# A change to a kernel

A Trainium2 kernel in raw Bass. Each change is traced through the code before it is run; then its result is given, and at the end why.

## The inputs

From the reference program:

~~~python
D_MODEL = 1024
BATCH = 1
SEQ = 512
DEPTH = 2
CTX_LEN = 256
GRID_W = 64
MIX_W = D_MODEL
FOURIER_W = MIX_W // 4
FOURIER_GROUPS = 4
FOURIER_GD = FOURIER_W // FOURIER_GROUPS
POOL_W = MIX_W // 4
POOL_WINDOWS = (2, 4, 8, 16)
POOL_GD = POOL_W // len(POOL_WINDOWS)
ATTN_W = MIX_W - FOURIER_W - POOL_W
QK_DIM = 64
V_DIM = 2 * QK_DIM
N_HEADS = ATTN_W // V_DIM
QK_W = N_HEADS * 2 * QK_DIM
Q_BLOCK = 128
ROPE_THETA = 10000.0
EPS = 1e-6
A_OFF = 0
B_OFF = A_OFF + FOURIER_W
Q_OFF = B_OFF + POOL_W
K_OFF = Q_OFF + QK_W
V_OFF = K_OFF + QK_W
G_OFF = V_OFF + ATTN_W
IN_W = G_OFF + MIX_W
HEAD_DIM = 128
RET_HEADS = D_MODEL // (2 * HEAD_DIM)
RET_DK = HEAD_DIM
RET_DV = HEAD_DIM
HGRN_HEADS = D_MODEL // (2 * HEAD_DIM)
HGRN_DK = HEAD_DIM
HGRN_DV = HEAD_DIM
RET_WIDTH = RET_HEADS * RET_DV
HGRN_WIDTH = HGRN_HEADS * HGRN_DV
MIX_WIDTH = RET_WIDTH + HGRN_WIDTH
RET_QK_W = RET_HEADS * RET_DK
HGRN_QK_W = HGRN_HEADS * HGRN_DK
IN_COLS = sum(SPLIT_SIZES)
D_FF = 2816
def setup_inputs(seed=0):
    out = dict(first_inputs(seed))
    for name, value in second_inputs(seed + 1).items():
        if name != "x":
            out[name + "_2"] = value
    return out
def setup_inputs(seed=0):
    import zlib
    import numpy as np
    out = dict(_drawn_inputs(seed))
    spreads = {}
    factors = {'norm_g': 3.99,
     'qk_norm_g': 8.0,
     'lam_vecs': 4.487,
     'subln_g': 7.383,
     'ret_norm_w_2': 26.189,
     'hgrn_norm_w_2': 27.146,
     'hgrn_lb_logits_2': 8.0,
     'norm1_w_2': 6.784,
     'norm2_w_2': 7.677,
     'ada_b_2': 3.791,
     'conv_b_2': 47.022,
     'final_norm_w_2': 7.33}
    for name, (base, spread) in spreads.items():
        noise = np.random.default_rng([zlib.crc32(name.encode()), seed]).standard_normal(out[name].shape)
        drawn = base * np.exp(spread * noise) if base else spread * noise
        out[name] = jnp.asarray(drawn.astype(out[name].dtype))
    for name, factor in factors.items():
        out[name] = (out[name] * factor).astype(out[name].dtype)
    return out
~~~

## The kernel

This version passes the check below. Parts that the changes do not touch are left out, as marked.

~~~python
import math
from collections import namedtuple
import numpy as np
import concourse.bass as bass
from concourse import mybir
F32 = mybir.dt.float32
F32R = mybir.dt.float32r
BF16 = mybir.dt.bfloat16
I32 = mybir.dt.int32
ALU = mybir.AluOpType
ACT = mybir.ActivationFunctionType
AX = mybir.AxisListType.X
P = 128
D = 1024
KT = D // P
TX = 512
TC = 256
TA = TX + TC
# ... lines 19 to 22 left out
FF = 2816
FFH = FF // P // 2
BLOCK = 32
# ... lines 26 to 35 stand in the diff
VALUE_AT = (0, 1, 2, 3, 5, 8, 11, 14)
GATE_AT = (4, 6, 7, 9, 10, 12, 16, 17)
# ... lines 38 to 40 left out
VECTORS = (("c", 8), ("c_ctx", 8), ("norm_g", 16), ("b_mod", 48), ("pool_scale", 4), ("subln_g", 2), ("qk_norm_g", 4),
           ("ret_norm_w_2", 8), ("hgrn_norm_w_2", 8), ("hgrn_lb_logits_2", 8), ("norm1_w_2", 16), ("norm2_w_2", 16),
           ("final_norm_w_2", 8), ("ada_b_2", 96), ("conv_b_2", 44), ("conv_w_2", 132))
def vector_places():
    at, places = 0, {}
    for name, n in VECTORS:
        places[name] = at
# ... lines 48 to 50 left out
def lay_out(inputs):
    a = {name: np.ascontiguousarray(value) for name, value in inputs.items()}
    laid = {name: a[name] for name in ("lam_vecs", "w_in", "w_out", "w_in_2", "w_out_2", "w_gate_2", "w_val_2", "w_down_2")}
    tokens = np.concatenate([a["x"][0], a["ctx"][0]], 0)
# ... lines 55 to 72 left out
def tables():
# ... lines 74 to 77 left out
    half = np.kron(np.eye(2), np.ones((QK, QK)))
# ... lines 79 to 86 left out
    rows = TX // GRID_W
# ... lines 88 to 100 left out
        half = c[:, :length // 2, :length // 2 + 1]
# ... lines 102 to 123 left out
    for half in LEVELS:
        mask = (k_ // (2 * half) == q_ // (2 * half)) & (k_ // half % 2 == 0)
        masks.append(mask.reshape(P, -1, 2 * half)[:, :, half:].reshape(P, -1))
    out["level_masks"] = np.concatenate(masks, 1).astype(np.int32)
# ... lines 128 to 137 stand in the diff
    vector_step scalar_step
    eps_set conditions_ready lam_dots lam_exp lam_ready
    first_mod_product first_mod_copied first_mod_turned norm_gain_ready
# ... lines 141 to 161 left out
QUERIES = (TA // P, TX // P)
OUTS = (2, 1)
SPAN = (TA, TX)
def unit(l, h, q):
    return l * HEADS * QUERIES[0] + h * QUERIES[l] + q
class Kernel:
    def __init__(self, nc, dram):
# ... lines 169 to 176 stand in the diff
        self.vector_steps = self.scalar_steps = 0
        self.col, self.columns = VECTOR_PLACES
# ... lines 179 to 183 left out
    def place(self, name, shape, dt=F32, at=None):
        size = 4
        for n in shape[1:]:
            size *= n
        t = self.nc.alloc_sbuf_tensor_at(name, shape, dt, offset=self.top if at is None else at)
        if at is None:
            self.top += (size + 31) // 32 * 32
        return t
    def place_shared(self):
        self.top = 16640
        self.xT = self.place("xT", [P, KT, TA])
        self.squares = self.place("squares", [P, 5, P])
        self.ident, self.ones, self.ones_half, self.dft_c, self.dft_ns = (self.squares[:, k, :] for k in range(5))
# ... lines 197 to 203 stand in the diff
        self.roots = self.place("inverse_roots", [P, 48])
        self.ssq = self.place("summed_squares", [P, TA])
        self.lower = self.top
        self.ps = self.nc.alloc_psum_tensor("ps", [P, 8, 512], F32)
    def place_first(self):
# ... lines 209 to 215 stand in the diff
                      [self.place(f"w_hi_first{j}", [P, D], F32R) for j in (0, 1)],
                      [self.place(f"w_lo_first{j}", [P, D], F32R, at=raw + 4096 * j) for j in range(3)])]
        self.rope = self.place("rope", [P, 2, TX])
        self.wblk = self.place("group_weights", [P, 2, 2, 2, P])
        self.norm_gain = self.place("norm_gain", [P, 2, 2, 8])
# ... lines 221 to 228 stand in the diff
        self.pool_mean = self.place("pool_mean", [P, 2, TA], at=spare + 12 * width)
        self.inv_count = self.place("inv_count", [P, 2, TX], at=spare + 12 * width + 6144)
        scratch = self.top
        self.a_q = [self.place(f"a_q{m}", [P, TA], F32R) for m in (0, 1)]
# ... lines 233 to 240 stand in the diff
        self.dft_x = self.place("dft_x", [P, 2, 2, FX], at=scratch)
        self.f_pair = self.place("f_paired", [P, 2, TA], at=scratch + 8192)
        self.f_edge = self.place("f_edge", [P, 2, 2, 2], at=scratch + 8192 + 6144)
        self.dft_ctx = self.place("dft_ctx", [P, 2, 1, FC], at=scratch + 16384)
        self.f_tok = self.place("f_tok", [P, TA // P, 2, P], at=scratch + 20480)
        self.lam_products = self.place("lam_products", [P, 2, 2, QK], at=self.top)
        self.head_sq = [self.place(f"head_sq{j}", [P, TA]) for j in (0, 1)]
        self.conditions = self.place("conditions", [P, 2, D])
# ... lines 249 to 252 left out
        self.mod_places = [self.place_mods("in", room + 16 * 3072, 1, self.conditions),
                           self.place_mods("out", low + 40960, 1, self.conditions)]
# ... lines 255 to 301 left out
        for tag, at in (("mixer", gates), ("ffn", gates + 16384)):
# ... lines 303 to 308 left out
    def modulation(self, l, first, n=1):
# ... lines 310 to 312 left out
    def column(self, name, k=0, n=1):
        return self.cols[:, self.col[name] + k:self.col[name] + k + n]
    def weight_tile(self, name, l, n, first=0, k=KT):
        return self.dram[name][l].rearrange("(k p) n -> p k n", p=P)[:, first:first + k, n * P:(n + 1) * P]
    def plan_tiles(self):
        self.tiles, self.stage_tiles, s = [], {}, self.sem
        only_x = lambda j: [(j, 0, TX)]
        rows = lambda pair: [[x[:, q, :] for q in range(x.shape[1])] for x in pair]
# ... lines 321 to 326 left out
        for l in (0, 1):
            bank = 1
            for n in (*range(TILE_Q), *heads, *range(TILE_G, TILE_G + KT)):
                parts = []
# ... lines 331 to 334 left out
            for n in range(8):
                parts = [((1 if l else 2) * (n % 2) + p, *cut) for p, cut in enumerate(LENGTHS[l])]
# ... lines 337 to 367 left out
        self.buffers, self.landed, self.load_after, self.round_after, self.split_after = [], [], [], [], []
        self.split, splits, at = [], [0, 0], {}
# ... lines 370 to 403 left out
        first, skips = {"in2": (0, (10, 20)), "out2": (1, ()), "ffn": (0, (20, 21))}[stage[0]]
# ... lines 405 to 408 left out
    def plan_chunks(self):
        self.chunks, self.chunks_done = {}, {}
        done, turns, landed, last = 0, {}, [0, 0], {}
# ... lines 412 to 456 left out
def load_tile(k, u):
    t, sync = k.tiles[u], k.nc.sync
    if k.load_after[u]:
        sync.wait_ge(*k.load_after[u])
    sync.dma_start(k.buffers[u][0].rearrange("p (k n) -> p k n", k=t.k), t.source).then_inc(k.landed[u][0], 16)
def round_tile(k, u):
    raw, hi, _ = k.buffers[u]
# ... lines 464 to 483 left out
def sum_features(k, out, values, ones, start=True, stop=True):
    for b in range(0, P, BLOCK):
        last = k.nc.tensor.matmul(out[b:b + BLOCK, :], values[:, b:b + BLOCK], ones, start=start, stop=stop)
    return last
def multiply_rows(k, u, p, rows, ready=None, after=None, spent=None):
    t, tensor = k.tiles[u], k.nc.tensor
    _, hi, lo = k.buffers[u]
    bank, first, count = t.parts[p]
    if rows[0] == 0:
        tensor.wait_ge(*k.split[u])
        if k.bank_free[u][p]:
            tensor.wait_ge(*k.bank_free[u][p])
    for q in rows:
        if ready:
            ready(q)
        cut = slice(q * P, (q + 1) * P)
        for n, (w, x) in enumerate(((hi, t.pair[0]), (hi, t.pair[1]), (lo, t.pair[0]))):
            last = tensor.matmul(k.ps[:, bank, 0:count], w[:, cut], x[q][:, first:first + count],
                                 start=(q == 0 and n == 0), stop=(q == t.k - 1 and n == 2))
        if q == t.k - 1:
            last.then_inc(k.part_done[u][p][0], 1)
        elif spent:
            last.then_inc(spent, 1)
        if after:
            after(q)
def multiply_part(k, u, p, ready=None, after=None):
    t, tensor = k.tiles[u], k.nc.tensor
    _, hi, lo = k.buffers[u]
    bank, first, count = t.parts[p]
# ... lines 513 to 530 left out
def multiply_tile(k, u, ready=None, after=None):
    for p in range(len(k.tiles[u].parts)):
        multiply_part(k, u, p, ready, after)
def multiply_staggered(k, u, lags, ready):
    for step in range(KT + lags[-1]):
        for n, lag in enumerate(lags):
            if 0 <= step - lag < KT:
                for p in range(len(k.tiles[u + n].parts)):
                    multiply_rows(k, u + n, p, (step - lag,), ready)
def linear_sync(k, stage, first=0):
# ... lines 541 to 557 left out
def early_tensor(k, call):
    s, tensor, own = k.sem, k.nc.tensor, k.stage_tiles[early_stage(call)]
    rows, biases = early(call)
    def ready(q):
        tensor.wait_ge(s.early_low, rows + q + 1)
    lags = EARLY_LAGS[call]
    for step in range(KT + lags[-1]):
# ... lines 565 to 580 left out
        last = tensor.matmul(k.ps[:, 2, 4 + n:5 + n], k.bias_sums[:, n, :], k.ones[:, 0:1], start=True, stop=True)
    last.then_inc(s.bias_summed, 1)
def early_ready(k, call):
    def ready(q):
# ... lines 585 to 587 left out
    s, scalar, (rows, _), (gain, _) = k.sem, k.nc.scalar, early(call), early_segment(k, call)
# ... lines 589 to 595 left out
    s, vector, rows = k.sem, k.nc.vector, early(call)[0]
# ... lines 597 to 601 left out
    s, vector, rows, (gain, _) = k.sem, k.nc.vector, early(call)[0], early_segment(k, call)
# ... lines 603 to 606 left out
    s, scalar, u, (_, shift) = k.sem, k.nc.scalar, k.stage_tiles[early_stage(call)][n], early_segment(k, call)
    at = early(call)[1] + n
# ... lines 609 to 613 left out
        last = scalar.activation(k.bias_products[n % 2][:, cut], k.buffers[u][0][:, cut], ACT.Copy, scale=shift[:, q:q + 1])
    last.then_inc(s.bias_product, 1)
def bias_vector(k, call, n):
    s, vector = k.sem, k.nc.vector
    vector.wait_ge(s.bias_product, early(call)[1] + n + 1)
    products = k.bias_products[n % 2]
# ... lines 620 to 622 left out
def early_norm_scalar(k, call, stage):
    s, scalar, (rows, biases), (_, shift) = k.sem, k.nc.scalar, early(call), early_segment(k, call)
# ... lines 625 to 645 left out
    scalar.activation(k.ssq[:, X_], spread_roots(k, TX), ACT.Copy).then_inc(s.early_moved, 1)
    scalar.wait_ge(s.bias_summed, biases // 3 + 1)
    scalar.activation(k.early_bias, k.ps[:, 2, 4:7], ACT.Copy).then_inc(s.bias_ready, 1)
    round_tile(k, own[5])
def early_norm_vector(k, call):
    s, vector, (rows, biases), (gain, shift) = k.sem, k.nc.vector, early(call), early_segment(k, call)
# ... lines 652 to 688 left out
def linear_gpsimd(k, stage, then, first=0, also=None):
# ... lines 690 to 700 left out
def linear_tensor(k, stage, ready=None, call=None):
    own, first = k.stage_tiles[stage], 0 if call is None else 3
# ... lines 703 to 739 left out
def load_chunks(k, stage, i):
    for c in k.chunks.get((stage, i), ()):
        if c.free:
            k.nc.gpsimd.wait_ge(k.sem.mod_done, c.free)
        k.nc.gpsimd.dma_start(k.mod_places[c.place][1][c.buffer][:, :], c.source).then_inc(c.landed[0], 16)
# ... lines 745 to 747 left out
def sum_chunk(k, c):
    vector, (conditions, w, products) = k.nc.vector, k.mod_places[c.place]
    vector.wait_ge(k.sem.condition_ready, c.conditions)
    vector.wait_ge(*c.landed)
    for n, (v, out, bias) in enumerate(c.outs):
        if c.done + n:
            vector.wait_ge(k.sem.mod_done, c.done + n)
        vector.tensor_tensor_reduce(out=products[:, :], in0=w[c.buffer][:, :], in1=conditions[:, v, :], scale=1.0,
                                    scalar=bias, op0=ALU.mult, op1=ALU.add, accum_out=out).then_inc(k.sem.mod_done, 1)
def load_condition(k, place, v, which):
    k.nc.sync.dma_start(k.mod_places[place][0][:, v, :], k.dram["conditions"][which:which + 1, :].broadcast_to(
        [P, D])).then_inc(k.sem.condition_landed, 16)
def scalar_load_condition(k, place, v, which, done=0):
    if done:
        k.nc.scalar.wait_ge(k.sem.mod_done, done)
    k.nc.scalar.dma_start(k.mod_places[place][0][:, v, :], k.dram["conditions"][which:which + 1, :].broadcast_to(
        [P, D])).then_inc(k.sem.condition_landed, 16)
def silu_conditions(k, place, earlier, rows):
    k.nc.scalar.wait_ge(k.sem.condition_landed, 16 * (earlier + len(rows)))
    for v in rows:
        row = k.mod_places[place][0][:, v, :]
        k.nc.scalar.activation(row, row, ACT.Silu).then_inc(k.sem.condition_ready, 1)
# ... lines 770 to 816 left out
        last = tensor.transpose(spread_roots(k, t)[:, q * P:(q + 1) * P], over, k.ident)
    last.then_inc(s.norm_spread, 1)
def norm_ready(k, call):
    def ready(q):
# ... lines 821 to 830 left out
def norm_root(k, call, t):
    scalar = k.nc.scalar
    scalar.activation(k.small[:, 60:61], k.eps[:, 0:1], ACT.Sqrt)
    scalar.wait_ge(k.sem.norm_summed, norms_before(call) + 1)
    at = 0
    for part in norm_sums(k, call):
        n = part.shape[1]
        last = scalar.activation(k.roots[:, at:at + n], part, ACT.Sqrt, bias=k.eps[:, 0:1], scale=1.0 / D)
        at += n
    last.then_inc(k.sem.norm_rooted, 1)
def first_rows_vector(k):
# ... lines 842 to 844 left out
    def scale(q):
        if q % 4 == 0:
            first_mod_vector(k, q // 4)
        if q >= 3:
            vector.wait_ge(s.h_low_v, 2 * (q - 2))
        for first, count, gain, _ in segments:
            cut = slice(first, first + count)
            vector.scalar_tensor_tensor(k.norm_tmp[q % 3][:, cut], k.xT[:, q, cut], gain[:, q:q + 1], rstd[:, cut],
                                        ALU.mult, ALU.mult).then_inc(s.normed, 1)
    def rest(q):
        for n, (first, count, _, shift) in enumerate(segments):
            cut = slice(first, first + count)
            vector.wait_ge(s.normed, 2 * q + n + 1)
            vector.wait_ge(s.h_high, 2 * q + n + 1)
            vector.scalar_tensor_tensor(k.h_lo[:, q, cut], k.norm_tmp[q % 3][:, cut], shift[:, q:q + 1],
                                        k.h_hi[:, q, cut].bitcast(F32), ALU.add, ALU.subtract).then_inc(s.h_low_v, 1)
    scale(0)
    scale(1)
    rest(0)
    scale(2)
    for q in range(3, KT):
        scale(q)
        rest(q - 2)
    rest(KT - 2)
# ... lines 869 to 888 stand in the diff
    return ready
def later_sums_tensor(k, squares, start, stop):
    tensor = k.nc.tensor
    for q in range(4):
        last = sum_features(k, k.ps[:, 4 + q, 0:1], squares[:, q * P:(q + 1) * P], k.ones[:, 0:1], start, stop)
# ... lines 894 to 898 left out
        last = tensor.transpose(k.ps[:, 4, q * P:(q + 1) * P], k.roots[:, q:q + 1].broadcast_to([P, P]), k.ident)
    last.then_inc(s.norm_spread, 1)
def later_rows_vector(k):
    s, vector, (_, _, gain, shift) = k.sem, k.nc.vector, first_norm_segments(k, 1)[0]
# ... lines 903 to 917 left out
    x, (bank, _, count) = k.xT[:, KT - 1, C_], k.tiles[u].parts[1]
# ... lines 919 to 923 left out
def later_rows_scalar(k):
    s, scalar, (_, _, _, shift) = k.sem, k.nc.scalar, first_norm_segments(k, 1)[0]
# ... lines 926 to 932 left out
def later_rows_ready(k):
    def ready(q):
        k.nc.tensor.wait_ge(k.sem.h_low_v, 16 + q + 1)
    return ready
# ... lines 937 to 954 left out
def context_scalar(k, step):
    s, scalar, (_, _, _, shift) = k.sem, k.nc.scalar, first_norm_segments(k, 1)[1]
    if step == CONTEXT_ROOTED:
        scalar.wait_ge(s.norm_summed, 3)
        scalar.activation(k.roots[:, 4:6], k.ps[:, 6, 0:2], ACT.Sqrt, bias=k.eps[:, 0:1], scale=1.0 / D).then_inc(
            s.norm_rooted, 1)
    if step in CONTEXT_ROWS:
        at = 2 * (step - CONTEXT_ROWS[0])
# ... lines 963 to 966 left out
def context_vector(k, step):
    s, vector, (_, _, gain, shift) = k.sem, k.nc.vector, first_norm_segments(k, 1)[1]
# ... lines 969 to 971 left out
    if step in CONTEXT_ROWS:
        at = 2 * (step - CONTEXT_ROWS[0])
# ... lines 974 to 984 left out
def norm_vector(k, call, t, segments, tmp, h, pair):
# ... lines 986 to 989 left out
    def scale(q):
        if q >= 3:
            vector.wait_ge(s.h_high, rows_before(call) + q - 2)
            vector.wait_ge(s.modulated, q - 2)
        vector.tensor_tensor(tmp[q % 3][:, 0:t], k.xT[:, q, 0:t], rstd, ALU.mult).then_inc(s.normed, 1)
# ... lines 995 to 1001 left out
        for first, count, gain, shift in segments:
# ... lines 1003 to 1008 left out
    def rest(q):
        if q % 3 == 0:
            vector.wait_ge(s.modulated, q + 1)
            vector.wait_ge(s.h_high, rows_before(call) + q + 1)
            vector.tensor_tensor(pair[1][:, q, 0:t], h[q % 3][:, 0:t], pair[0][:, q, 0:t].bitcast(F32),
                                 ALU.subtract).then_inc(s.h_low_v, 1)
# ... lines 1015 to 1021 left out
def norm_scalar(k, call, t, segments, tmp, pair, gains=None, third=None):
    s, scalar = k.sem, k.nc.scalar
    norm_root(k, call, t)
    for q in range(KT):
# ... lines 1026 to 1030 left out
        for first, count, gain, shift in segments:
            cut = slice(first, first + count)
            last = scalar.activation(pair[0][:, q, cut], tmp[q % 3][:, cut], ACT.Identity, bias=shift[:, q:q + 1],
                                     scale=gain[:, q:q + 1])
# ... lines 1035 to 1052 left out
FIRST_LAGS, SECOND_LAGS = ((0, 1), (0, 2)), (0, 2, 3)
# ... lines 1054 to 1075 left out
def place_of(k, i, cut=slice(0, TA)):
    return k.proj[:, i, cut]
def key_place(k, h, cut=slice(0, TA)):
    return k.proj[:, 4 + 3 * h, cut]
def query_place(k, h, cut=slice(0, TA)):
    return k.proj[:, 5 + 3 * h, cut]
# ... lines 1082 to 1088 stand in the diff
        first_products(k, l, s)
    def context_ready(q):
        k.nc.tensor.wait_ge(k.sem.h_low_v, 24 + q + 1)
    for i, u in enumerate(k.stage_tiles["in", l]):
        if i < 2:
            continue
        both = len(k.tiles[u].parts) == 2
        for p in range(len(k.tiles[u].parts)):
            def side(q):
                point = POINTS[0 if both else 1].get((p, q))
                if point is not None:
                    for s in (6, 7, 8) if i == 2 and point == 0 else (4 * i + point,):
                        first_products(k, l, s)
            multiply_part(k, u, p, context_ready if l and i == 4 and p == 1 else None, side)
# ... lines 1103 to 1125 left out
def fourier_tensor(k, l, s):
    n, tensor = k.sem, k.nc.tensor
    if s == 3:
        tensor.wait_ge(n.group_weights_landed, 16)
# ... lines 1130 to 1140 left out
    if 11 <= s < 15:
# ... lines 1142 to 1144 left out
        tensor.wait_ge(n.tables_landed, 48 * (l + 1))
# ... lines 1146 to 1177 left out
    n, tensor, (first, length, g) = k.sem, k.nc.tensor, pool_parts(l)[m]
# ... lines 1179 to 1188 left out
    n, tensor, at, own = k.sem, k.nc.tensor, HEADS * l + h, k.stage_tiles["in", l]
# ... lines 1190 to 1223 left out
    n, tensor, at = k.sem, k.nc.tensor, unit(l, h, j)
    first, count = keys_of(j)
# ... lines 1226 to 1238 left out
    for m, bank, column, b, w in SCORE_PIECES[j >= TX // P]:
        out, keys = k.ps[:, bank, column:column + w], slice(first + b, first + b + w)
        tensor.matmul(out, k.a_q[m][:, cut], k.a_khi[m][:, keys], start=True, stop=False)
        last = tensor.matmul(out, k.a_qz[:, at % 2, m, :], k.proj_r[:, 4 + 3 * h, keys], start=False, stop=True)
# ... lines 1243 to 1248 left out
        at, (first, count) = unit(l, h, j), keys_of(j)
# ... lines 1250 to 1258 left out
        at, (first, count) = unit(l, h, j), keys_of(j)
# ... lines 1260 to 1283 left out
    n, tensor, (first, count) = k.sem, k.nc.tensor, LENGTHS[l][p]
# ... lines 1285 to 1291 left out
        last = tensor.transpose(k.ps[:, bank, c * P:(c + 1) * P], query_place(k, h, cut), k.ident)
# ... lines 1293 to 1327 left out
def first_evacuate(k, l, i, p):
    n, scalar, u = k.sem, k.nc.scalar, k.stage_tiles["in", l][i]
    t = k.tiles[u]
    bank, first, count = t.parts[p]
# ... lines 1332 to 1342 left out
    else:
        h, kind = divmod(i - 4, 3)
        at = HEADS * l + h
        if kind == 2:
            scalar.activation(place_of(k, i, cut), product, ACT.Copy).then_inc(n.evacuated_a, 1)
        else:
# ... lines 1349 to 1354 left out
            scalar.activation(place_of(k, i, cut), product, ACT.Copy,
                              scale=k.column("qk_norm_g", 2 * l + 1 - kind)).then_inc(n.evacuated_a, 1)
# ... lines 1357 to 1406 left out
    at = 0
    for p, (first, length) in enumerate(LENGTHS[l]):
        a, half = place_of(k, g, slice(first, first + length)), length // 2
# ... lines 1410 to 1418 left out
    n, vector, half = k.sem, k.nc.vector, even.shape[1] - 1
# ... lines 1420 to 1423 left out
def pool_scalar(k, l, m):
    if m >= 2 * parts_of(l):
        return
    n, scalar, (first, length, g) = k.sem, k.nc.scalar, pool_parts(l)[m]
    scalar.wait_ge(n.pool_product, 4 * l + m + 1)
    scalar.activation(place_of(k, 2 + g, slice(first, first + length)), k.ps[:, POOL_BANKS[m], 0:length], ACT.Copy,
                      scale=k.column("pool_scale", 2 * l + g)).then_inc(n.pool_stored, 1)
def rope_scalar(k, l, h, r):
    n, scalar, at = k.sem, k.nc.scalar, HEADS * l + h
# ... lines 1433 to 1447 left out
    n, at = k.sem, HEADS * l + h
# ... lines 1449 to 1453 left out
    n, scalar, at = k.sem, k.nc.scalar, HEADS * l + h
# ... lines 1455 to 1469 left out
    n, scalar, at = k.sem, k.nc.scalar, unit(l, h, j)
# ... lines 1471 to 1484 left out
        last = vector.tensor_scalar(k.a_qz[other, :, m, :], k.squares[other, 0:2, :], 0.0, None, ALU.mult)
# ... lines 1486 to 1488 left out
def attention_scalar(k, l, s):
    n, scalar = k.sem, k.nc.scalar
    for h, j in scored_at(l, s - VALUE_LAG[l]):
        at = unit(l, h, j)
# ... lines 1493 to 1495 left out
        scalar.activation(out, out, ACT.Square, accum_out=head_sums(k, h, j, 1)).then_inc(n.head_stored, 1)
    for h, j in scored_at(l, s - 4):
        at, (first, count) = unit(l, h, j), keys_of(j)
# ... lines 1499 to 1503 left out
    for h, j in scored_at(l, s - 1):
        at, (first, count) = unit(l, h, j), keys_of(j)
# ... lines 1506 to 1509 left out
        for m in (0, 1):
            total = st[:, 4:5] if m else k.first_sums[:, h, j:j + 1]
            scalar.activation(k.a_p[at % 2][m][:, 0:count], score_view(k, count)[:, m, :], ACT.Exp, bias=st[:, 2 + m:3 + m],
                              scale=k.q_scales[:, h, 0, 2 * j + m:2 * j + m + 1], accum_out=total).then_inc(n.exped, 1)
# ... lines 1514 to 1568 left out
    bank, first, count = k.tiles[u].parts[p]
    vector.wait_ge(n.gate_curved, KT * parts_of(0) * l + parts_of(l) * (i - 16) + p + 1)
    place = place_of(k, GATE_AT[i - 16], slice(first, first + count))
    vector.scalar_tensor_tensor(place, place, 1.0, k.ps[:, bank, 0:count], ALU.add, ALU.mult).then_inc(n.evacuated_v, 1)
POOL_STEPS = (13, 17, 19, 22)
def pool_vector(k, l, m):
# ... lines 1575 to 1577 left out
    first, length, g = pool_parts(l)[m]
    cut, edge = slice(first, first + length), 16
    low, high, whole = slice(0, 64), slice(64, P), slice(0, P)
    vector.wait_ge(*k.evacuated[k.stage_tiles["in", l][2 + g]])
    if m == 0:
        vector.wait_ge(n.tables_landed, 48 * (l + 1))
# ... lines 1584 to 1586 left out
        for at in (0, edge + length):
# ... lines 1588 to 1592 left out
    for dst, src, d0, d1, reach, rows in sums:
# ... lines 1594 to 1596 left out
    for rows, src in ((low, 1), (high, 2)):
# ... lines 1598 to 1603 left out
        last = vector.tensor_tensor(mean[rows, g, cut], mean[rows, g, cut], pad[rows, 0, edge:edge + length], ALU.subtract)
# ... lines 1605 to 1608 left out
    n, vector, at = k.sem, k.nc.vector, HEADS * l + h
# ... lines 1610 to 1621 left out
        place, sines = (key_place, query_place)[j](k, h, X_), k.ssq[:, X_]
# ... lines 1623 to 1631 left out
        first, count = LENGTHS[0][j]
# ... lines 1633 to 1738 left out
def first_out_tensor(k, l):
    n, own = k.sem, k.stage_tiles["out", l]
    parts = range(parts_of(l))
    def ready(q):
# ... lines 1743 to 1789 left out
def first_out_gpsimd(k, l):
# ... lines 1791 to 1793 left out
    for i, u in enumerate(own):
        load_chunks(k, ("out", l), i)
        if i and (l == 0 or i < KT - 1):
            split_tile(k, u + 1)
# ... lines 1798 to 1818 stand in the diff
    sync.dma_start(k.rope[:, :, :], dram["rope_axial"]).then_inc(s.rope_landed, 16)
# ... lines 1820 to 1874 stand in the diff
                                        k.column("b_mod", first, 4), ALU.add)
    settle_vector(k, last)
    first_norm_gain(k, 0, 4 * half, 4)
    vector.wait_ge(s.norm_gain_ready, 2 * half + 2)
# ... lines 1879 to 1901 stand in the diff
        if q:
            vector.wait_ge(s.start_added, q)
        vector.tensor_tensor(k.ssq[:, :], k.ssq[:, :], k.head_sq[q % 2][:, :], ALU.add).then_inc(s.start_added, 1)
    vector.wait_ge(s.start_added, KT)
    vector.tensor_copy(k.small[:, 61:62], k.eps[:, :]).then_inc(s.squares_summed, 1)
# ... lines 1907 to 1929 stand in the diff
    settle_vector(k, vector.tensor_tensor(k.lam_products[:, :, :, :], k.lamv[:, :, 0:4:2, :], k.lamv[:, :, 1:4:2, :],
                                          ALU.mult))
    vector.tensor_reduce(k.small[:, 2:6], k.lam_products[:, :, :, :].rearrange("p l a k -> p (l a) k"), AX, ALU.add).then_inc(
        s.lam_dots, 1)
def lam_scalar(k):
    scalar = k.nc.scalar
    scalar.wait_ge(k.sem.lam_dots, 1)
    scalar.activation(k.small[:, 2:6], k.small[:, 2:6], ACT.Exp).then_inc(k.sem.lam_exp, 1)
# ... lines 1938 to 1948 left out
def first_norm_gain(k, l, first, n):
    s, vector = k.sem, k.nc.vector
    for v in range(2):
        vector.scalar_tensor_tensor(k.norm_gain[:, l, v, first:first + n], k.mod1[:, l, v, 8 + first:8 + first + n], 1.0,
                                    k.column("norm_g", 8 * l + first, n), ALU.add, ALU.mult).then_inc(s.norm_gain_ready, 1)
def later_norm_gain(k):
    k.nc.vector.wait_ge(k.sem.mod_done, k.chunks_done["out", 0])
    first_norm_gain(k, 1, 0, KT)
    k.nc.vector.wait_ge(k.sem.norm_gain_ready, 6)
# ... lines 1958 to 1964 stand in the diff
            sync.dma_start(k.dft_x[:, :, :, :], k.dram["dft_x"]).then_inc(s.tables_landed, 16)
            sync.dma_start(k.dft_ctx[:, :, :, :], k.dram["dft_ctx"]).then_inc(s.tables_landed, 16)
            sync.dma_start(k.inv_count[:, :, :], k.dram["inv_count"]).then_inc(s.tables_landed, 16)
def first_residual(k, l):
    def evacuate(u):
        t, vector, whole = k.tiles[u], k.nc.vector, slice(0, SPAN[l])
# ... lines 1971 to 2000 left out
def bounds_scalar(k):
    scalar = k.nc.scalar
    scalar.wait_ge(k.sem.bound_max, 1)
    scalar.activation(k.small[:, 16:24], k.small[:, 16:24], ACT.Exp).then_inc(k.sem.bound_exp, 1)
def layer_vectors(k, l, j):
    s, vector = k.sem, k.nc.vector
    vector.wait_ge(s.mod_done, k.chunks_done[((("out", 1), ("in2", 0)), (("ffn", 0, 1), ("in2", 1)))[l][j]])
    vector.scalar_tensor_tensor(k.gains2[:, 8 * j:8 * j + 8], k.modulation(l, (SC1, SC2)[j], 8), 1.0,
                                k.column(("norm1_w_2", "norm2_w_2")[j], 8 * l, 8), ALU.add, ALU.mult).then_inc(
# ... lines 2010 to 2016 left out
def second_start_sync(k):
# ... lines 2018 to 2022 left out
    sync.dma_start(k.rope2[:, :, :], k.dram["rope_half"]).then_inc(s.second_tables_landed, 16)
    sync.dma_start(k.decay[:, :, :], k.dram["decay"]).then_inc(s.second_tables_landed, 16)
    for j, mask in enumerate(k.masks):
        n = min(TC, P + QK * len(LEVELS) - TC * j)
        sync.dma_start(mask[:, 0:n], k.dram["level_masks"][:, TC * j:TC * j + n]).then_inc(s.second_tables_landed, 16)
# ... lines 2028 to 2057 left out
def mixer_tensor_middle(k, l, i):
# ... lines 2059 to 2076 left out
    if 15 <= i < 27:
        r, step = (i - 15) // 3, (i - 15) % 3
# ... lines 2079 to 2243 left out
def mixer_scalar_products(k, l, i):
# ... lines 2245 to 2260 left out
    if i in (15, 18, 21, 24):
        scalar.wait_ge(s.r_v_turned, at + (i - 15) // 3 + 1)
        scalar.activation(k.r_v[:, :, :].rearrange("p c n -> p (c n)"), k.ps[:, 6, :], ACT.Copy).then_inc(s.r_v_copied, 1)
    if i == 18:
        scalar.wait_ge(s.g_state, l + 1)
        scalar.activation(k.f[:, 2 * TX:3 * TX], k.ps[:, 4, :], ACT.Copy).then_inc(s.g_state_in, 1)
    if i in (17, 20, 23, 26):
        r = (i - 17) // 3
        scalar.wait_ge(s.r_combined, at + r + 1)
        scalar.activation(k.r_out[:, r, :], k.ps[:, 6, :], ACT.Copy).then_inc(s.r_stored, 1)
# ... lines 2271 to 2286 left out
def square_head(k, l, n, value):
    if 8 * l + n >= 2:
        k.nc.scalar.wait_ge(k.sem.m_squared, 8 * l + n - 1)
    for q in range(TX // P):
        last = k.nc.scalar.activation(k.square_head[:, n % 2, q * P:(q + 1) * P], value[:, q * P:(q + 1) * P], ACT.Square,
                                      accum_out=k.roots[:, 4 * n + q:4 * n + q + 1])
    last.then_inc(k.sem.m_squared, 1)
GATE_ORDER = (4, 5, 6, 7, 0, 1, 2, 3)
def round_head(k, l, n):
    s, scalar = k.sem, k.nc.scalar
    scalar.wait_ge(s.m_gated, 8 * l + GATE_ORDER.index(n) + 1)
    scalar.activation(k.mixed[0][:, head_row(n), :], head_value(k, n), ACT.Copy).then_inc(s.m_high, 1)
def mixer_ready(k, l):
    def ready(q):
# ... lines 2301 to 2429 left out
def ffn_scalar(k, l, half):
    s, scalar = k.sem, k.nc.scalar
    own = k.stage_tiles["ffn", l, half]
    def evacuate(u):
# ... lines 2434 to 2436 left out
        if u % 2 == 0:
# ... lines 2438 to 2440 left out
            scalar.activation(k.conv[:, :], product, ACT.Identity, bias=k.column("conv_b_2", 22 * l + half * FFH + i),
                              scale=k.column("conv_w_2", 66 * l + 44 + half * FFH + i)).then_inc(s.conv_linear, 1)
        else:
            scalar.wait_ge(*k.evacuated[u - 1])
            scalar.activation(k.conv[:, :], k.conv[:, :], ACT.Silu).then_inc(s.conv_silu, 1)
    return evacuate
def ffn_ready(k, l, half):
    def ready(q):
# ... lines 2449 to 2477 left out
def final_sync(k):
    s, sync = k.sem, k.nc.sync
    for q in range(0, KT, 2):
        sync.wait_ge(s.final_scaled, q + 2)
        sync.dma_start(k.dram["out"][:, q:q + 2, :], k.final_y[:, q:q + 2, :]).then_inc(s.out_stored, 16)
    sync.wait_ge(s.out_stored, 16 * KT // 2)
def first_tile(k, stage):
    return k.stage_tiles[stage][0]
# ... lines 2486 to 2492 stand in the diff
            norm_tensor(k, 2, TX)
        mixer_tensor(k, l)
# ... lines 2495 to 2595 left out
def kernel(**inputs):
# ... lines 2597 to 2600 left out
    dram = {k: nc.dram_tensor(f"in_{k}", v.shape, mybir.dt.from_np(v.dtype), kind="ExternalInput").ap()
            for k, v in arrays.items()}
    dram["out"] = nc.dram_tensor("out", (P, KT, TX), F32, kind="ExternalOutput").ap()
# ... lines 2604 to 2611 left out
~~~

## The check

Each version is built for the chip and then run in the instruction-level simulator with its race detector on. The run must end, and the outputs must be finite and agree with the reference within bounds. A version can fail by a data race, a semaphore race, a deadlock, NaN or inf, wrong values, a read of memory that it has not written, or a refusal by the build. The simulator fills memory that was never written with NaN and refuses most reads of bytes that still belong to an earlier tile.

## Change 1, to the kernel above

~~~diff
--- before.py
+++ after.py
@@ -26,10 +26,9 @@
 LEVELS = (1, 2, 4, 8, 16, 32, 64)
 SLOT = FFH * P
 MOD_COLS = 512
-MOD_ORDER = (0, 2, 1)
-MOD_SLOTS = 3
+MOD_ORDER = (0, 2, 1, 3)
+MOD_SLOTS = 4
 MOD_BLOCKS = MOD_COLS // P
-MOD_SUMS = (12, 13, 14, 15)
 X_, C_ = slice(0, TX), slice(TX, TA)
 HALVES = (slice(0, QK), slice(QK, P))
 LENGTHS = (((0, TX), (TX, TC)), ((0, TX),))
@@ -128,10 +127,10 @@
     out["inv_count"] = inv_counts(TX).astype(f4)
     return out
 SIGNALS = """
-    consts_landed columns_landed x_landed0 x_landed1 rope_landed lam_landed group_weights_landed tables_landed
+    consts_landed columns_landed x_landed0 x_landed1 x_landed2 x_landed3 rope_landed lam_landed group_weights_landed tables_landed
     second_tables_landed out_stored
-    first_mod_landed0 first_mod_landed1 first_mod_landed2
-    sum_landed0 sum_landed1 sum_landed2 sum_landed3 start_summed start_squared start_added
+    first_mod_landed0 first_mod_landed1 first_mod_landed2 first_mod_landed3 first_mod_landed4 first_mod_landed5
+    first_mod_landed6 first_mod_landed7 pads_cleared versions_chosen start_squared start_added
     condition_landed condition_ready
     weight_landed0 weight_landed1 weight_landed2 second_landed0 second_landed1 second_landed2 weight_rounded weight_split weight_split_v x_used weight_used evacuated_a evacuated_v
     mod_landed0 mod_landed1 mod_done
@@ -169,8 +168,9 @@
         self.nc, self.dram = nc, dram
         self.sem = Signals(*(nc.alloc_semaphore(name) for name in SIGNALS))
         s = self.sem
-        self.first_mod_landed = (s.first_mod_landed0, s.first_mod_landed1, s.first_mod_landed2)
-        self.sum_landed = (s.sum_landed0, s.sum_landed1, s.sum_landed2, s.sum_landed3)
+        self.x_landed = (s.x_landed0, s.x_landed1, s.x_landed2, s.x_landed3)
+        self.first_mod_landed = ((s.first_mod_landed0, s.first_mod_landed1), (s.first_mod_landed2, s.first_mod_landed3),
+                                 (s.first_mod_landed4, s.first_mod_landed5), (s.first_mod_landed6, s.first_mod_landed7))
         self.weight_landed = ((s.weight_landed0, s.weight_landed1, s.weight_landed2),
                               (s.second_landed0, s.second_landed1, s.second_landed2))
         self.mod_landed = (s.mod_landed0, s.mod_landed1)
@@ -197,7 +197,6 @@
         self.cols = self.place("cols", [P, self.columns])
         self.mod1 = self.place("mod1", [P, 2, 2, 24])
         self.mod2 = self.place("mod2", [P, 96])
-        self.act_c = self.place("act_c", [P, 16])
         self.eps = self.place("eps", [P, 1])
         self.small = self.place("small", [P, 64])
         self.minus_half = self.place("minus_half", [P, 16])
@@ -209,7 +208,7 @@
         low = self.lower
         self.h_hi = self.place("h_hi", [P, KT, TA], F32R)
         self.h_lo = self.place("h_lo", [P, KT, TA], F32R)
-        self.first_mod_rows = [self.place(f"first_mod_rows{b}", [P, MOD_COLS], at=low + 3072 * (5 + b))
+        self.first_mod_rows = [self.place(f"first_mod_rows{b}", [P, MOD_COLS], at=low + 3072 * (4 + b))
                                for b in range(MOD_SLOTS)]
         raw = self.top
         self.ring = [([self.place(f"w_raw_first{j}", [P, D]) for j in range(3)],
@@ -221,8 +220,6 @@
         room = self.top
         self.proj = self.place("proj", [P, 18, TA])
         self.proj_r = self.place("proj_rounded", [P, 18, TA], F32R, at=room)
-        self.mod_chunks = [self.place(f"first_mod{c}", [P, KT, MOD_COLS], at=room + c * 4 * KT * MOD_COLS)
-                           for c in range(MOD_SLOTS)]
         self.f_bx = self.place("f_bx", [P, 2, 1152], at=room + 7 * 3072)
         width, spare = TX + 32, room + 10 * 3072
         self.pool_pad = self.place("pool_pad", [P, 3, width], at=spare)
@@ -233,8 +230,10 @@
         self.a_khi = [self.place(f"a_khi{m}", [P, TA], F32R) for m in (0, 1)]
         self.a_p = [[self.place(f"a_p{b}{m}", [P, TA]) for m in (0, 1)] for b in (0, 1)]
         self.a_pt = self.place("a_pt", [P, TA // P, P])
-        places = (scratch + 3 * 3072, scratch + 3 * 3072 + 4096, scratch + 6 * 3072, scratch + 6 * 3072 + 4096)
-        self.start_rows = [self.place(f"start_mod_rows{m}", [P, D], at=at) for m, at in enumerate(places)]
+        chunk = 4 * KT * MOD_COLS
+        self.mod_chunks = [self.place(f"first_mod{c}", [P, KT, MOD_COLS], at=at)
+                           for c, at in enumerate((room, room + chunk, room + 2 * chunk, scratch + 3 * 3072))]
+        self.act_c = self.place("act_c", [P, KT, BLOCK], at=scratch + 3 * 3072 + chunk)
         self.norm_tmp = [self.place(f"norm_tmp{b}", [P, TA], at=scratch + b * 3072) for b in range(3)]
         self.norm_h = [self.place(f"norm_h{b}", [P, TA], at=scratch + (3 + b) * 3072) for b in range(3)]
         self.square = self.place("square", [P, TA], at=scratch + 6 * 3072)
@@ -869,20 +868,22 @@
     rest(KT - 1)
 def first_rows_scalar(k):
     s, scalar, segments = k.sem, k.nc.scalar, first_norm_segments(k, 0)
-    scalar.activation(k.small[:, 62:63], k.eps[:, 0:1], ACT.Sqrt)
+    norm_root(k, 0, TA)
     copy_first_mod(k, 0)
-    norm_root(k, 0, TA)
     copy_first_mod(k, 1)
     for q in range(KT):
         if q in (1, 2):
             round_tile(k, q - 1)
         if q == 3:
             copy_first_mod(k, 2)
+        if q == 4:
+            copy_first_mod(k, 3)
         for n, (first, count, _, shift) in enumerate(segments):
             cut = slice(first, first + count)
             scalar.wait_ge(s.normed, 2 * q + n + 1)
             scalar.activation(k.h_hi[:, q, cut], k.norm_tmp[q % 3][:, cut], ACT.Identity, bias=shift[:, q:q + 1]).then_inc(
                 s.h_high, 1)
+    silu_conditions(k, 0, 0, (0, 1))
 def first_rows_ready(k):
     def ready(q):
         k.nc.tensor.wait_ge(k.sem.h_low_v, 2 * q + 2)
@@ -1082,7 +1083,10 @@
 def value_blocks(k, h):
     return k.proj[:, 6 + 3 * h, :].rearrange("p (c n) -> p c n", n=P)
 def first_tensor(k, l, ready):
-    multiply_staggered(k, k.stage_tiles["in", l][0], FIRST_LAGS[l], ready)
+    if l:
+        multiply_staggered(k, k.stage_tiles["in", l][0], FIRST_LAGS[l], ready)
+    else:
+        first_rows_tensor(k, k.stage_tiles["in", l][0])
     if l:
         context_tensor(k, CONTEXT_SUMMED)
     for s in range(6):
@@ -1798,21 +1802,19 @@
 def start_sync(k):
     s, sync, dram = k.sem, k.nc.sync, k.dram
     sync.dma_start(k.cols[:, :], dram["columns"]).then_inc(s.columns_landed, 16)
-    for half in (0, 1):
-        rows = slice(half * KT // 2, (half + 1) * KT // 2)
-        sync.dma_start(k.xT[:, rows, :], dram["tokens"][:, rows, :]).then_inc((s.x_landed0, s.x_landed1)[half], 16)
+    for part, landed in enumerate(k.x_landed):
+        rows = slice(2 * part, 2 * part + 2)
+        sync.dma_start(k.xT[:, rows, :], dram["tokens"][:, rows, :]).then_inc(landed, 16)
+    sync.dma_start(k.squares[:, :, :], dram["squares"]).then_inc(s.consts_landed, 16)
     load_first_chunk(k, 0)
+    load_first_chunk(k, 1)
+    load_tile(k, 0)
+    load_tile(k, 1)
+    load_first_chunk(k, 2)
+    load_first_chunk(k, 3)
+    load_tile(k, 2)
     for v in (0, 1):
         load_condition(k, 0, v, v)
-    load_start_rows(k, 0)
-    load_start_rows(k, 1)
-    sync.dma_start(k.squares[:, :, :], dram["squares"]).then_inc(s.consts_landed, 16)
-    load_first_chunk(k, 1)
-    load_start_rows(k, 2)
-    load_start_rows(k, 3)
-    load_first_chunk(k, 2)
-    for u in (0, 1):
-        load_tile(k, u)
     sync.dma_start(k.lamv[:, :, :, :].rearrange("p l a k -> p (l a k)"),
                    dram["lam_vecs"].rearrange("l a k -> (l a k)").rearrange("(o n) -> o n", o=1).broadcast_to(
                        [P, 512])).then_inc(s.lam_landed, 16)
@@ -1820,55 +1822,67 @@
     sync.dma_start(k.wblk[:, :, :, :, :], dram["group_weights"]).then_inc(s.group_weights_landed, 16)
 def load_first_chunk(k, j):
     c = MOD_ORDER[j]
-    source = k.dram["w_mod_first"].rearrange("(k p) n -> p k n", p=P)[:, :, c * MOD_COLS:(c + 1) * MOD_COLS]
-    k.nc.sync.dma_start(k.mod_chunks[j][:, :, :], source).then_inc(k.first_mod_landed[j], 16)
-def load_start_rows(k, m):
-    n = MOD_SUMS[m]
-    k.nc.sync.dma_start(k.start_rows[m][:, :], k.dram["w_mod_turned"][0, n * P:(n + 1) * P, :]).then_inc(k.sum_landed[m], 16)
+    for half, landed in enumerate(k.first_mod_landed[j]):
+        rows = slice(half * KT // 2, (half + 1) * KT // 2)
+        source = k.dram["w_mod_first"].rearrange("(k p) n -> p k n", p=P)[:, rows, c * MOD_COLS:(c + 1) * MOD_COLS]
+        k.nc.sync.dma_start(k.mod_chunks[j][:, rows, :], source).then_inc(landed, 16)
 def start_tensor(k):
     s, tensor = k.sem, k.nc.tensor
-    tensor.wait_ge(s.conditions_ready, 1)
-    first_mod_tensor(k, 0, range(KT))
     tensor.wait_ge(s.consts_landed, 16)
     tensor.wait_ge(s.squares_summed, 1)
     for q in range(6):
         last = sum_features(k, norm_sums(k, 0)[0][:, q:q + 1], k.ssq[:, q * P:(q + 1) * P], k.ones[:, 0:1])
     last.then_inc(s.norm_summed, 1)
-    first_mod_tensor(k, 1, range(4))
+    first_mod_tensor(k, 0)
     tensor.wait_ge(s.norm_inverted, 1)
     for q in range(6):
         over = k.roots[:, q:q + 1].broadcast_to([P, P])
         last = tensor.transpose(spread_roots(k, TA)[:, q * P:(q + 1) * P], over, k.ident)
     last.then_inc(s.norm_spread, 1)
+    first_mod_tensor(k, 1)
     turn_first_mod(k, 0)
-    first_mod_tensor(k, 1, range(4, KT))
     turn_first_mod(k, 1)
-    first_mod_tensor(k, 2, range(KT))
-    turn_first_mod(k, 2)
+def first_rows_tensor(k, u):
+    ready = first_rows_ready(k)
+    for step in range(KT + 1):
+        if step == 3:
+            first_mod_tensor(k, 2)
+        for n in (0, 1):
+            if 0 <= step - n < KT:
+                for p in range(len(k.tiles[u + n].parts)):
+                    multiply_rows(k, u + n, p, (step - n,), ready)
+        if step == 3:
+            first_mod_tensor(k, 3)
+            turn_first_mod(k, 2)
+            turn_first_mod(k, 3)
 def first_mod_product(k, j):
-    return k.ps[0:2, (2, 3, 2)[j], :]
+    return k.ps[:, (2, 3, 3, 6)[j], :]
 def first_mod_columns(k, j):
-    return k.ps[:, (7, 7, 3)[j], 8 * (j % 2):8 * (j % 2) + 2 * MOD_BLOCKS]
-def first_mod_tensor(k, j, rows):
+    return k.ps[:, (7, 7, 3, 3)[j], 8 * (j % 2):8 * (j % 2) + 2 * MOD_BLOCKS]
+def first_mod_tensor(k, j):
     s, tensor = k.sem, k.nc.tensor
-    if rows[0] == 0:
-        tensor.wait_ge(k.first_mod_landed[j], 16)
-    for q in rows:
-        last = tensor.matmul(first_mod_product(k, j), k.act_c[:, q:2 * KT:KT], k.mod_chunks[j][:, q, :],
-                             start=(q == 0), stop=(q == KT - 1))
-    if rows[-1] == KT - 1:
-        last.then_inc(s.first_mod_product, 1)
+    tensor.wait_ge(s.conditions_ready, 1)
+    for half, landed in enumerate(k.first_mod_landed[j]):
+        tensor.wait_ge(landed, 16)
+        for g in range(4):
+            q = 4 * half + g
+            last = tensor.matmul(first_mod_product(k, j)[g * BLOCK:(g + 1) * BLOCK, :], k.act_c[:, q, :],
+                                 k.mod_chunks[j][:, q, :], start=(half == 0), stop=(half == 1))
+    last.then_inc(s.first_mod_product, 1)
 def turn_first_mod(k, j):
     s, tensor = k.sem, k.nc.tensor
+    tensor.wait_ge(s.versions_chosen, 1)
     tensor.wait_ge(s.first_mod_copied, j + 1)
     for b in range(MOD_BLOCKS):
-        last = tensor.matmul(first_mod_columns(k, j)[:, 2 * b:2 * b + 2], k.first_mod_rows[j][0:2, b * P:(b + 1) * P],
-                             k.ident[0:2, 0:2], start=True, stop=True)
+        last = sum_features(k, first_mod_columns(k, j)[:, 2 * b:2 * b + 2], k.first_mod_rows[j][:, b * P:(b + 1) * P],
+                            versions(k))
     last.then_inc(s.first_mod_turned, 1)
+def versions(k):
+    return k.small[:, 10:12]
 def first_mod_vector(k, half):
     s, vector = k.sem, k.nc.vector
-    vector.wait_ge(s.first_mod_turned, 2 + half)
-    for j in ((0, 1), (2,))[half]:
+    vector.wait_ge(s.first_mod_turned, 2 + 2 * half)
+    for j in (2 * half, 2 * half + 1):
         first = MOD_BLOCKS * MOD_ORDER[j]
         for v in (0, 1):
             last = vector.tensor_tensor(k.mod1[:, 0, v, first:first + 4], first_mod_columns(k, j)[:, v::2],
@@ -1879,23 +1893,25 @@
 def start_scalar(k):
     s, scalar = k.sem, k.nc.scalar
     scalar.wait_ge(s.columns_landed, 16)
-    scalar.activation(k.act_c[:, :], k.column("c", 0, 16), ACT.Silu).then_inc(s.conditions_ready, 1)
+    scalar.wait_ge(s.pads_cleared, 1)
+    scalar.activation(k.act_c[:, :, 0:2], k.column("c", 0, 16).rearrange("p (v q) -> p q v", v=2), ACT.Silu).then_inc(
+        s.conditions_ready, 1)
     for q in range(KT):
-        scalar.wait_ge((s.x_landed0, s.x_landed1)[q // 4], 16)
+        scalar.wait_ge(k.x_landed[q // 2], 16)
         if q >= 2:
             scalar.wait_ge(s.start_added, q - 1)
         scalar.activation(k.head_sq[q % 2][:, :], k.xT[:, q, :], ACT.Square).then_inc(s.start_squared, 1)
-    silu_conditions(k, 0, 0, (0, 1))
     scalar.wait_ge(s.eps_set, 1)
 def copy_first_mod(k, j):
     s, scalar = k.sem, k.nc.scalar
     scalar.wait_ge(s.first_mod_product, j + 1)
-    scalar.activation(k.first_mod_rows[j][0:2, :], first_mod_product(k, j), ACT.Copy).then_inc(s.first_mod_copied, 1)
+    scalar.activation(k.first_mod_rows[j][:, :], first_mod_product(k, j), ACT.Copy).then_inc(s.first_mod_copied, 1)
 def start_vector(k):
     s, vector = k.sem, k.nc.vector
     init = [0.8 - 0.6 * math.exp(-0.3 * l) for l in range(2)]
     vector.memset(k.eps[:, :], EPS).then_inc(s.eps_set, 1)
     vector.memset(k.minus_half[:, :], -0.5).then_inc(s.eps_set, 1)
+    vector.memset(k.act_c[:, :, :], 0.0).then_inc(s.pads_cleared, 1)
     settle_vector(k, vector.memset(k.ssq[:, :], 0.0))
     for q in range(KT):
         vector.wait_ge(s.start_squared, q + 1)
@@ -1907,23 +1923,10 @@
     vector.wait_ge(s.columns_landed, 16)
     for l in range(2):
         vector.tensor_scalar(k.small[:, 8 + l:9 + l], k.column("subln_g", l), 0.5 * (1.0 - init[l]), None, ALU.mult)
-    sum_start_rows(k, 0)
-    sum_start_rows(k, 1)
+    vector.wait_ge(s.consts_landed, 16)
+    vector.tensor_reduce(versions(k), k.ident.rearrange("p (b n) -> p n b", n=BLOCK)[:, 0:2, :], AX, ALU.add).then_inc(
+        s.versions_chosen, 1)
     norm_invert(k, 0, TA)
-    sum_start_rows(k, 2)
-    sum_start_rows(k, 3)
-    vector.wait_ge(s.start_summed, 2 * len(MOD_SUMS))
-def sum_start_rows(k, m):
-    s, vector, n = k.sem, k.nc.vector, MOD_SUMS[m]
-    conditions, _, products = k.mod_places[0]
-    vector.wait_ge(s.condition_ready, 2)
-    vector.wait_ge(k.sum_landed[m], 16)
-    for v in (0, 1):
-        if m or v:
-            vector.wait_ge(s.start_summed, 2 * m + v)
-        vector.tensor_tensor_reduce(out=products[:, :], in0=k.start_rows[m][:, :], in1=conditions[:, v, :], scale=1.0,
-                                    scalar=k.column("b_mod", n), op0=ALU.mult, op1=ALU.add,
-                                    accum_out=k.mod1[:, 0, v, n:n + 1]).then_inc(s.start_summed, 1)
 def lam_dots_vector(k):
     s, vector = k.sem, k.nc.vector
     vector.wait_ge(s.lam_landed, 16)
@@ -1958,7 +1961,7 @@
 def first_sync(k, l):
     s, sync, own = k.sem, k.nc.sync, k.stage_tiles["in", l]
     for i, u in enumerate(own):
-        if l or i > 1:
+        if l or i > 2:
             load_tile(k, u)
         if i == 3:
             sync.wait_ge(s.weight_used, own[0] + 1)
@@ -2486,7 +2489,7 @@
 def tensor_program(k):
     start_tensor(k)
     for l in range(2):
-        first_tensor(k, l, later_rows_ready(k) if l else first_rows_ready(k))
+        first_tensor(k, l, later_rows_ready(k) if l else None)
         first_out_tensor(k, l)
     for l in range(2):
         if l == 0:
~~~

### Trace

1. The hunks in order.
 - Constants: MOD_ORDER becomes (0, 2, 1, 3), MOD_SLOTS becomes 4, and MOD_SUMS goes.
 - SIGNALS and `__init__`: four `x_landed`, eight `first_mod_landed` as four pairs, `pads_cleared`, `versions_chosen`. `sum_landed` and `start_summed` go.
 - Places: `act_c` moves to scratch as [P, 8, 32]. `first_mod_rows` starts at h_hi row 4 with four slots. `mod_chunks` gains a fourth at scratch + 9216. `start_rows` goes.
 - `first_rows_scalar`: `norm_root` comes first, a copy of chunk 3 is added at q == 4, and the silu of the conditions moves to the end.
 - `first_tensor`: layer 0 uses the new `first_rows_tensor`.
 - `start_sync`: new load order, tiles 0, 1 and 2 loaded there.
 - `start_tensor`, `first_mod_*`, `turn_first_mod`: products on 32-column strips in banks 2, 3, 3, 6; turns in banks 7, 7, 3, 3. Chunks 2 and 3 move into the row loop.
 - `first_mod_vector`: waits for 2 turns, then 4.
 - `start_scalar`, `start_vector`: padded `act_c`, `versions`, no start sums.
 - `first_sync`: tiles from i = 3. `tensor_program`: passes None for layer 0.

2. Is the new product arithmetically right? `act_c[:, q, :]` is [128, 32] with columns 0 and 1 set and the rest zero. For g = 0..3 it writes partitions 32g to 32g + 31 of one bank, first with q = g (start), then with q = 4 + g (stop). Each g owns a quadrant. The Trainium skill's PSUM page states that a zero region is bank × written quadrants, so four open groups do not clear each other. All 128 rows are written. `versions` sums `ident` over four blocks, so entry (p, n) is 1 exactly where p % 32 = n. The turn therefore adds the four strips and yields two columns per block. The numbers are correct.

3. Are the pads written before being read? `vector.memset(k.act_c...)` increments `pads_cleared`; scalar waits for it before the Silu; tensor waits for `conditions_ready`. The chain closes. `versions` is read after `tensor.wait_ge(s.versions_chosen, 1)`, and the reduce follows `wait_ge(s.consts_landed, 16)`. Whether small[:, 10:12] has another user lies partly in omitted lines; the printed uses are 2:6, 8:10, 16:24 and 60:63.

4. Do the new bytes clash? A chunk is 4·8·512 = 16384 bytes. Chunk 3 spans scratch + 9216 to 25600, and `act_c` runs to 26624. `norm_tmp` ends at 9216, so it misses both. `dft_ctx` at scratch + 16384 overlaps chunk 3, but its load follows `sync.wait_ge(s.weight_used, own[0] + 1)`. If that count means use of tile 0, it follows the chunk products in tensor's order; the increment itself is not printed. `proj` shares room with chunks 0 to 2, and its first evacuation needs tile 0 done, which is later than step 3 of the loop.

5. `first_mod_rows` slots lie in h_hi rows 4 to 7. Row 4 of h_hi is written after `normed` reaches 9, which vector reaches only past `first_mod_vector(k, 1)`, hence after all four turns. That also covers reuse of the slots.

6. Moving chunks 2 and 3 into the row loop creates a cross-engine question: can tensor reach their turns before vector needs them? On vector, `scale(q)` runs `first_mod_vector(k, q // 4)` when q % 4 == 0. Half 0 waits for `first_mod_turned` 2. Half 1 waits for 2 + 2·1 = 4, at the entry of `scale(4)`.

7. Vector's order by hand, from the unchanged code: scale(0), scale(1), rest(0), scale(2); then in the loop q = 3: scale(3), rest(1); q = 4: scale(4), rest(2); q = 5: scale(5), rest(3). Layer 0 has two segments, so each rest adds 2 to `h_low_v`. On entry to scale(4) only rest(0) and rest(1) have issued, so `h_low_v` can be at most 4.

8. Tensor's order. `start_tensor` turns chunks 0 and 1, so `first_mod_turned` = 2, which releases scale(0). In `first_rows_tensor`:
 - step 0: row 0 of tile 0, `ready(0)` waits for `h_low_v` 2, met by rest(0).
 - step 1: row 1 of tile 0, waits for 4, met by rest(1); then row 0 of tile 1.
 - step 2: row 2 of tile 0, `ready(2)` waits for 2·2 + 2 = 6.
 The sixth increment comes from rest(2), which stands after scale(4) in vector's stream.

9. scale(4) waits for `first_mod_turned` 4. The third and fourth increments come from `turn_first_mod(k, 2)` and `turn_first_mod(k, 3)`, issued at the end of step 3, after the rows of step 2 and after row 3, which itself waits for 8. Tensor at step 2 waits on vector's rest(2); vector before rest(2) waits on tensor's step 3. Neither can advance.

10. Could another line break this cycle? `first_mod_turned` is incremented only in `turn_first_mod`. In layer 0 the printed increment of `h_low_v` is in `rest`, and vector's own count `wait_ge(s.h_low_v, 2 * (q - 2))` fits only that producer. `multiply_rows` calls `ready(q)` for every row, with `ready = first_rows_ready(k)`, so passing None from `tensor_program` does not bypass it. Before the change all turns preceded the rows, so vector's wait was safe.

11. Does scalar add to it? Its copy of chunk 2 at q == 3 waits for `first_mod_product` 3, issued at tensor's step 3, so scalar stalls too. That is a consequence: rows 0 to 2 of `h_high` are already done, and rest(0) and rest(1) need no more.

12. Remaining places. The silu moved to the end has its landing wait inside `silu_conditions`. The removed `start_summed` waits guarded sums that no longer exist. Four tokens loads of two rows match `k.x_landed[q // 2]`. None of these ends the run earlier.

13. Weighing: the wait cycle between tensor at step 2 (`h_low_v` ≥ 6) and vector at scale(4) (`first_mod_turned` ≥ 4) exists on every schedule, because both streams are in order. The run is expected to stop there, early in layer 0, with no output. The forecast is a deadlock.

Verdict before the run: it deadlocks (chance of passing: 3 in 100).

### Result

The version deadlocked.

~~~text
DeadlockException: Deadlock detected!
simulate(): machine quiescent with 48 timeline(s) still parked — deadlock:
  core 0 I-1262: parked on SemWait { wait: SyncWait { sync_type: semaphore, id: 162, ant_name: Some("h_low_v"), wait_mode: sem_ge_imm, wait_value: Some(6), wait_reg: None }, receive_overhead_ns: 29 }
  core 0 I-13298: parked on SemWait { wait: SyncWait { sync_type: semaphore, id: 149, ant_name: Some("first_mod_product"), wait_mode: sem_ge_imm, wait_value: Some(3), wait_reg: None }, receive_overhead_ns: 8 }
~~~

## Trying a fix

Steps 8 and 9 found this. `h_low_v` 6 is tensor's `ready(2)`; `first_mod_product` 3 is scalar's `copy_first_mod(k, 2)`. Only two of 48 waits are shown. Both products and turns must precede `ready(2)`; the front of step 1 also precedes tile 1.

~~~diff
--- before.py
+++ after.py
@@ -1846,14 +1846,13 @@
     ready = first_rows_ready(k)
     for step in range(KT + 1):
-        if step == 3:
+        if step == 1:
             first_mod_tensor(k, 2)
+            first_mod_tensor(k, 3)
+            turn_first_mod(k, 2)
+            turn_first_mod(k, 3)
         for n in (0, 1):
             if 0 <= step - n < KT:
                 for p in range(len(k.tiles[u + n].parts)):
                     multiply_rows(k, u + n, p, (step - n,), ready)
-        if step == 3:
-            first_mod_tensor(k, 3)
-            turn_first_mod(k, 2)
-            turn_first_mod(k, 3)
 def first_mod_product(k, j):
     return k.ps[:, (2, 3, 3, 6)[j], :]
~~~

Tensor reaches the turns after only `ready(0)`. Scalar's copies at q == 3 and q == 4 need `normed` up to 8, which scale(0) to scale(3) supply before scale(4) waits for four turns, so the cycle is gone. Bank 3 already held turned columns beside tiles 0 and 1 in the passing version. The remaining risks are bank 6 and small[:, 10:12], whose other users may stand in left-out lines; they look moderate. Chance of passing: 74 in 100.

The patched version passed the check.

The run confirms that the wait cycle is gone and that the banks and `small[:, 10:12]`, guessed at from left-out lines, pass; the patched version was not run on a chip. The patch cures the fault. It gives up rows 1 to 3 of tile 0 and rows 0 to 2 of tile 1 ahead of the last turns, and any row between chunk 2's product and its turn. For the cycle alone the front of step 2 would do, since it also precedes `ready(2)`. "must precede `ready(2)`" holds for vector's present order; reordering `scale` and `rest` could also serve, if both `rest(2)` and `rest(3)` came before `scale(4)`, because row 3 waits for `h_low_v` 8.

## Why change 1 failed

The rule comes from the code: each engine meets its waits in stream order, so a wait must not depend, directly or through other engines' waits, on an increment that stands behind it in its own stream.

In the passing original the same vector order was safe because `start_tensor` made every turn before any row. A chip would hang too, since these are plain unsatisfiable semaphore waits.

The trace in hindsight. The forecast was right, and steps 7 to 9 decided it. The failing run shows the waits of steps 8 and 11. Vector's wait for `first_mod_turned` 4 is not among the two shown; it follows from the printed code. So does step 11's reading of scalar's stall as a consequence: `rest(2)` needs `h_high` 6, already given by scalar's rows 0 to 2. Steps 3 and 4 rested partly on left-out lines, for other users of `small[:, 10:12]` and for the increment of `weight_used`. The failing run stopped before settling those doubts; the patched version passes with both places unchanged. It also shows that the padded product and the `versions` turns of step 2 pass the check.

To carry over. When work that produces a signal is moved behind another wait, in a loop or elsewhere, write out in order the streams of every engine on the path and check the count that can have been reached on entry to each wait, including how far a consumer's software pipelining puts later stages ahead of earlier results.
